# A change to a kernel

A Trainium2 kernel in raw Bass. Each change is traced through the code before it is run; then its result is given, and at the end why.

## The inputs

From the reference program:

~~~python
D_MODEL = 1024
BATCH = 1
SEQ = 512
DEPTH = 1
DEC_BATCH = 8
DEC_SEQ = 8
PAST_LEN = 1024
PAGE_SIZE = 128
MIX_WIDTH = D_MODEL
ATTN_WIDTH = MIX_WIDTH // 2
LRU_WIDTH = MIX_WIDTH - ATTN_WIDTH
N_HEADS = 4
V_DIM = ATTN_WIDTH // N_HEADS
QK_DIM = V_DIM // 2
N_LRU_BLOCKS = 8
LRU_BLOCK = LRU_WIDTH // N_LRU_BLOCKS
CONV_W = 4
LRU_C = 8.0
IN_WIDTH = 3 * ATTN_WIDTH + 2 * LRU_WIDTH
N_GROUPS = 4
EXPERTS_PER_GROUP = 8
N_EXPERTS = N_GROUPS * EXPERTS_PER_GROUP
TOP_K = 2
D_EXPERT = D_MODEL // 4
Q_BLOCK = 128
LN_EPS = 1e-5
DEEPNORM_ALPHA = (2 * DEPTH) ** 0.25
DEEPNORM_BETA = (8 * DEPTH) ** -0.25
kernel_name = 'hymba_diffattn_rglru_hmoe_step'
F32 = jnp.float32
~~~

The reference program's inputs, by name, type and shape:

~~~text
x_prompt: float32 [1, 512, 1024]
x_sample: float32 [8, 8, 1024]
cache_k: float32 [1, 80, 128, 4, 128]
cache_v: float32 [1, 80, 128, 4, 128]
state_h: float32 [1, 8, 512]
state_conv: float32 [1, 8, 3, 512]
page_table: int32 [8, 8]
w_in: float32 [1, 1024, 2560]
lambda_q1: float32 [1, 64]
lambda_k1: float32 [1, 64]
lambda_q2: float32 [1, 64]
lambda_k2: float32 [1, 64]
subln_g: float32 [1, 128]
conv_w: float32 [1, 4, 512]
conv_b: float32 [1, 512]
w_rg_a: float32 [1, 8, 64, 64]
b_rg_a: float32 [1, 8, 64]
w_rg_x: float32 [1, 8, 64, 64]
b_rg_x: float32 [1, 8, 64]
lru_lambda: float32 [1, 512]
w_out: float32 [1, 1024, 1024]
ln1_g: float32 [1, 1024]
ln1_b: float32 [1, 1024]
w_group_router: float32 [1, 1024, 4]
b_group_router: float32 [1, 4]
w_expert_router: float32 [1, 1024, 32]
b_expert_router: float32 [1, 32]
w_gate_e: float32 [1, 32, 1024, 256]
w_up_e: float32 [1, 32, 1024, 256]
w_down_e: float32 [1, 32, 256, 1024]
ln2_g: float32 [1, 1024]
ln2_b: float32 [1, 1024]
~~~

## The kernel

This version passes the check below. Parts that the changes do not touch are left out, as marked.

~~~python
from contextlib import ExitStack
import concourse.bass as bass
from concourse import mybir
F32, I32 = mybir.dt.float32, mybir.dt.int32
BF16, F16 = mybir.dt.bfloat16, mybir.dt.float16
ALU, ACT, AX = mybir.AluOpType, mybir.ActivationFunctionType, mybir.AxisListType
P = 128
D, SEQ, NB, SD, PAST, PAGE = 1024, 512, 8, 8, 1024, 128
NPG = PAST // PAGE
TS = NB * SD
T = SEQ + TS
NT = (T + P - 1) // P
KD = D // P
NH, W = 4, 512
IN_W = 5 * W
NBLK, BLK = 8, 64
HALF = T // 2
XSEG = SEQ + 3
SSEG = SD + 3
XLW = XSEG + NB * SSEG
NG, EPG, NE, FE = 4, 8, 32, 256
# ... lines 22 to 29 left out
NEXTRA = 2 * PAIRS - NE
# ... lines 31 to 35 left out
ALPHA, EPS, LRU_C = 2.0 ** 0.25, 1e-5, 8.0
LAM_INIT = 0.8 - 0.6
NEG = -1e30
GUW, DW = 2 * KD * FE, 2 * D
TILEW = GUW + DW
# ... lines 41 to 47 left out
A_BD = A_VN + NT * W
A_STG = A_BD + 2 * 4 * P
A_MSK = A_STG + 4 * W
A_WIN = 2 * 2 * TILEW
A_CAT = A_WIN + 2 * KD * W
A_KN = A_CAT + KD * T
A_QD = A_KN + NH * T
A_MOE = RING * 2 * TILEW
A_X1T = A_MOE
A_QZ = A_QD + NB * NH * 32
A_RT = A_X1T + KD * T
# ... lines 59 to 64 left out
def build(nc, A, O):
    es = ExitStack()
    with es:
        def sem(name):
            return es.enter_context(nc.semaphore(name))
        arena = es.enter_context(nc.sbuf_tensor("arena", [P, A_END], F32))
        ps = es.enter_context(nc.psum_tensor("ps", [P, 8, 512], F32))
        x1_dram = nc.dram_tensor("x1_rows", (2 * T, D), F32, kind="Internal").ap()
        y_rows = nc.dram_tensor("y_rows", (2 * T, D), F32, kind="Internal").ap()
        def area(at, *dims):
# ... lines 75 to 77 left out
            v = arena[:, at:at + n]
# ... lines 79 to 84 left out
        def small(*dims):
# ... lines 86 to 88 left out
            at = top[0]
            top[0] += n
            assert top[0] <= A_END, top[0]
            return area(at, *dims)
        rtop = [A_RT]
        def rtemp(*dims):
# ... lines 95 to 97 left out
            at = rtop[0]
            rtop[0] += n
            assert rtop[0] <= A_X, rtop[0]
            return area(at, *dims)
        xT = area(A_XT, KD, T)
        win = [area(A_WIN + i * KD * W, KD, W) for i in range(2)]
        xl = area(A_XL, 4, XLW)
        xc, rg, ig, th, hh = [area(A_LRU + i * 4 * T, 4, T) for i in range(5)]
        bd = area(A_BD, 2, 4, P)
        cat = area(A_CAT, KD, T)
        kTn = area(A_KN, NH, T)
        vn = area(A_VN, NT, W)
        qs = area(A_QZ, NH, SEQ)
        qd = area(A_QD, NB, NH, 32)
        x = area(A_X, NT, D)
        A_SPARE = A_X
        assert A_SPARE + TILEW <= A_LN + D
        lng, lnb = area(A_LN, D), area(A_LN + D, D)
        kstage = area(A_STG, 2, W)
        rows_in = area(A_STG + 2 * W, W)
        ends_out = area(A_BD, W)
        glr = area(A_PE, 4, T)
        osb = [area(A_STG + 2 * W, NH, P), area(A_STG, NH, P)]
        osq = area(A_STG + 3 * W, NH, P)
# ... lines 122 to 129 left out
        assert A_TMP + 8 * SEQ <= A_V1 and A_V1 + NPG * W <= A_VN and A_LRU + 20 * T <= A_VN
        def pages(*parts):
            return [area(at + g * W, W) for at, n in parts for g in range(n)]
        kpages = [pages((A_WIN + NPG * W, 8)), pages((A_QZ + NH * SEQ, 4), (A_V1 + NPG * W, 3), (A_BD + W, 1)), pages((A_WIN, 8))]
        vpages = [pages((A_V1, 8)), pages((A_V, 8)), pages((A_KN, 4), (A_VN, 4))]
        assert A_V1 + (NPG + 3) * W <= A_VN and 4 * W <= NH * T and A_QZ + NH * SEQ + 4 * W <= A_X
# ... lines 136 to 138 left out
        osm = [area(A_STG + i * P, P) for i in range(2)]
        oTs = area(A_STG + W, NB, 32)
        oTq = area(A_STG + 2 * W, NB, 32)
        oTr = area(A_STG + 3 * W, NB, 32)
        wout = area(A_WIN, KD, D)
        x1T = area(A_X1T, KD, T)
        xg = [area(A_MOE, D), area(A_MORE, D), area(A_MORE + D, D)]
        xTm = area(A_MOE + D, KD, P)
# ... lines 147 to 149 left out
        ysb = [area(at, D) for at in (A_MOE + 2 * D + 6 * P, A_MORE + 2 * D, A_MORE + 3 * D)]
        assert A_MOE + 2 * D + 6 * P + 2 * W <= A_MORE
# ... lines 152 to 164 left out
        sc = small(32)
# ... lines 166 to 179 left out
        wr, rbias = rtemp(KD, NG + NE), rtemp(NG + NE)
# ... lines 181 to 195 left out
        run, more, before, upto = rtemp(NE), rtemp(NE), rtemp(NE), rtemp(NE)
# ... lines 197 to 200 left out
        at = A_X1T + 2 * NT * P
        assert A_MOE + D <= at
        pairoh = area(at, 2 * NT, NPAIR)
        cmp8 = area(at + 2 * NT * NPAIR, 2 * NT, NPAIR)
        at += 4 * NT * NPAIR
        pairrow = area(at, NT * NPAIR).bitcast(F16).rearrange("p (n c) -> p n c", c=NPAIR)
        assert SPARE >= 2 * T
        at = A_RT - NEXTRA * (NE + 1)
        assert at >= A_MOE + 2 * D + 6 * P + 2 * W
        xsel, xexp = area(at, NEXTRA, NE), area(at + NEXTRA * NE, NEXTRA)
        assert RING == 3 and I_PREV < 48 and 2 * T // (CAP + 1) <= NEXTRA
        s_x = [sem(f"x_in{t}") for t in range(NT)]; s_win0 = sem("w_in_first_half"); s_win = [sem(f"w_in{i}") for i in range(2)]
        s_par = sem("params_in"); s_bdin = sem("gate_blocks_in"); s_pt = sem("page_table_in")
        s_cst = sem("constants"); s_ln1 = sem("ln1_and_lambdas_in"); s_rt = sem("router_in"); s_lc = sem("late_constants")
# ... lines 215 to 220 left out
        s_gelu = sem("gelu_done"); s_glm = sem("lru_gated")
# ... lines 222 to 225 left out
        s_sp = sem("prompt_scores"); s_mxp = sem("prompt_max"); s_exp = sem("prompt_exp")
        s_w = sem("prompt_weights"); s_wt = sem("weights_transposed"); s_wc = sem("wT_ready")
        s_pvp = sem("prompt_values"); s_oc = sem("o_copied"); s_var = sem("rms_in")
        s_rs = sem("rms_out"); s_on = sem("o_normed"); s_ot = sem("o_transposed"); s_oe = sem("o_in_cat")
        s_kin = [sem(f"keys_in{i}") for i in range(3)]; s_vin = [sem(f"values_in{i}") for i in range(3)]
        s_ktp = [sem(f"keys_transposed{i}") for i in range(2)]
        s_ktc = [sem(f"kT_bank{i}_read") for i in range(2)]
        s_qc = sem("query_block"); s_sc = sem("sample_scores"); s_mxs = sem("sample_max")
        s_exs = sem("sample_exp"); s_ptp = sem("probs_transposed"); s_pta = sem("pT_by_act"); s_ptd = sem("pT_by_dve")
        s_pvs = sem("sample_values"); s_os = sem("o_scaled"); s_cmb = sem("maps_combined"); s_oct = sem("combined_read")
        s_sq = sem("o_squared"); s_sqm = sem("square_sums"); s_srs = sem("sample_rms"); s_cat = sem("cat_done")
        s_wo = sem("w_out_in"); s_op = sem("merged"); s_opr = sem("merge_bank_read")
        s_mv = sem("ln_stats"); s_rstd = sem("ln_rstd"); s_x1 = sem("x1_ready")
        s_x1d = sem("x1_stored"); s_x1t = sem("x1_transposed"); s_x1e = [sem(f"x1T_half{i}") for i in range(2)]
        s_lgt = sem("logits_psum")
        s_ln2 = sem("ln2_params_in")
        s_re = sem("route_exp_in"); s_rx = sem("route_exp"); s_oh = sem("choice_onehots"); s_rk = sem("ranks_psum")
        s_ab = sem("slot_onehots"); s_tab = sem("slot_table_psum"); s_idx = sem("slot_table_ready"); s_xinfo = sem("further_experts"); s_info = sem("routing_done")
        s_wgu = [[sem(f"w_gate_up{i}_{u}") for u in range(2)] for i in range(RING)]
        s_wd = [[sem(f"w_down{i}_{u}") for u in range(2)] for i in range(RING)]
        s_wsp = sem("spare_slot_weights");
        s_gi = sem("gather_index"); s_gx = [sem(f"rows_gathered{i}") for i in range(RING)]; s_xt = sem("rows_transposed")
        s_xa = sem("xTm_half0"); s_xd = sem("xTm_half1")
# ... lines 249 to 258 left out
        def rows(t):
            return P if t < NT - 1 else TS
# ... lines 261 to 264 left out
        for i in range(NT - 1):
            n = min(NH, W // ((i + 1) * P))
# ... lines 267 to 272 left out
        def full_rounds(engine, further=0):
# ... lines 274 to 278 left out
        def _(sp):
            def load_x(t):
                if t < NT - 1:
                    sp.dma_start(x[:, t, :], A["x_prompt"][0, t * P:(t + 1) * P, :]).then_inc(s_x[t], 16)
                else:
                    sp.dma_start(x[0:TS, t, :], A["x_sample"].rearrange("b s d -> (b s) d")).then_inc(s_x[t], 16)
            def load_w(n, cols, done):
                src = w_in[:, ORDER[n] * W:(ORDER[n] + 1) * W].rearrange("(k p) n -> p k n", p=P)
                sp.dma_start(win[n % 2][:, :, cols], src[:, :, cols]).then_inc(done, 16)
# ... lines 288 to 294 left out
            for n in range(1, len(ORDER)):
                if n >= 2:
                    sp.wait_ge(s_pj, [4, 8, 20][n - 2])
                load_w(n, slice(0, W), s_win[n % 2])
# ... lines 299 to 301 left out
            def keys(b):
                at = [sp.value_load(ptab[0:1, bass.ds(b * NPG + g, 1)], min_val=0, max_val=n_phys - 1) for g in range(NPG)]
# ... lines 304 to 307 left out
                elif b == 2:
                    sp.wait_ge(s_pj, 33)
                else:
                    sp.wait_ge(s_ktp[1], 4 * (b - 2))
                for g in range(NPG):
                    sp.dma_start(kpages[b % 3][g], ck[bass.ds(at[g] * PAGE, PAGE), :]).then_inc(s_kin[b % 3], 16)
            for b in range(NB):
                keys(b)
            wo = A["w_out"][0].rearrange("(k p) n -> p k n", p=P)
            sp.wait_ge(s_ktp[1], 4 * (NB - 2))
            sp.dma_start(wout[:, 0:KD // 2, :], wo[:, 0:KD // 2, :]).then_inc(s_wo, 16)
            sp.wait_ge(s_ktp[1], 4 * (NB - 1))
            sp.dma_start(wout[:, KD // 2:, :], wo[:, KD // 2:, :]).then_inc(s_wo, 16)
            wg = A["w_gate_e"][0].rearrange("e d f -> (e d) f")
            wu = A["w_up_e"][0].rearrange("e d f -> (e d) f")
            wd = A["w_down_e"][0].rearrange("e f d -> (e f) d")
            def load_gate_up(e, at, done):
                sp.dma_start(arena[:, at:at + GUW // 2], wg[bass.ds(e * D, D), :].rearrange("(p k) f -> p (k f)", p=P)).then_inc(done, 16)
                sp.dma_start(arena[:, at + GUW // 2:at + GUW], wu[bass.ds(e * D, D), :].rearrange("(p k) f -> p (k f)", p=P)).then_inc(done, 16)
            def load_down(e, at, done):
                sp.dma_start(area(at, 2, D), wd[bass.ds(e * FE, FE), :].rearrange("(a p) d -> p a d", p=P)).then_inc(done, 16)
            sp.wait_ge(s_cat, 1)
            sp.wait_ge(s_out, 16 * 6)
            sp.wait_ge(s_kout[0], 16 * 3)
            sp.wait_ge(s_kout[1], 16 * 2)
            for slot in range(RING):
                if slot == RING - 1:
                    sp.wait_ge(s_op, NT)
                for u in range(2):
                    at = (2 * slot + u) * TILEW
                    load_gate_up(2 * slot + u, at, s_wgu[slot][u])
                    load_down(2 * slot + u, at + GUW, s_wd[slot][u])
# ... lines 340 to 370 left out
            with sp.Fori(ROUND0 - 2, sp.value_load(info[0:1, I_PREV:I_PREV + 1], min_val=ROUND0 - 1, max_val=ROUNDS - 1)) as prev:
# ... lines 372 to 377 left out
            sp.dma_start(x[0:TS, NT - 1, :], x1_dram[SEQ:T]).then_inc(s_ln2, 16)
# ... lines 379 to 386 left out
            for t in range(NT):
# ... lines 388 to 390 left out
                else:
                    sp.dma_start(O["y_sample"].rearrange("b s d -> (b s) d"), out2[0:TS, t, :]).then_inc(s_res, 16)
            sp.wait_ge(s_res, 16 * NT)
        @block.gpsimd
        def _(q):
# ... lines 396 to 401 left out
            g.affine_select(out=ident, in_=ident, compare_op=ALU.not_equal, fill=1.0, base=0,
                            pattern=[[-1, P]], channel_multiplier=1).then_inc(s_cst, 1)
            g.memset(rows_in, 0.0).then_inc(s_cst, 1)
            q.wait_ge(s_cst, 2)
            q.dma_start(rows_in[0:4, :], A["conv_w"][0]).then_inc(s_par, 16)
            for at, name in ((4, "conv_b"), (7, "lru_lambda")):
                q.dma_start(rows_in[at:at + 1, :], A[name][0:1, :]).then_inc(s_par, 16)
            for at, name in ((5, "b_rg_a"), (6, "b_rg_x")):
                q.dma_start(rows_in[at:at + 1, :], A[name].rearrange("o n b -> o (n b)")).then_inc(s_par, 16)
# ... lines 411 to 430 left out
            g.memset(nhalf, -0.5).then_inc(s_cst, 1)
            cv = A["cache_v"][0].rearrange("n s h d -> (n s) (h d)")
            n_phys = A["cache_v"].shape[1]
            def values(b, ready):
                at = [q.value_load(ptab[0:1, bass.ds(b * NPG + g, 1)], min_val=0, max_val=n_phys - 1) for g in range(NPG)]
                ready()
                for g_ in range(NPG):
                    q.dma_start(vpages[b % 3][g_], cv[bass.ds(at[g_] * PAGE, PAGE), :]).then_inc(s_vin[b % 3], 16)
# ... lines 439 to 448 left out
            q.dma_start(O["v_sample"][0].rearrange("b s h d -> (b s) (h d)"), vn[0:TS, NT - 1, :]).then_inc(s_out, 16)
# ... lines 450 to 461 left out
            def query(b):
                q.wait_ge(s_sc, b)
                q.wait_ge(s_cst, 3)
                g.tensor_copy(qcur, qd[:, b, :, :] if isinstance(b, int) else
                              arena[:, bass.ds(A_QD + b * (NH * 32), NH * 32)].rearrange("p (h c) -> p h c", h=NH)).then_inc(s_qc, 1)
# ... lines 467 to 470 left out
            g.affine_select(out=tri, in_=tri, compare_op=ALU.is_gt, fill=0.0, base=0, pattern=[[1, P]], channel_multiplier=-1).then_inc(s_lc, 1)
            g.iota(io128i, pattern=[[1, P]], base=0, channel_multiplier=0).then_inc(s_lc, 1)
            g.iota(toki, pattern=[[P, NT]], base=0, channel_multiplier=1).then_inc(s_lc, 1)
            g.tensor_copy(qcur, qd[:, 0, :, :]).then_inc(s_qc, 1)
            def tails_free():
                q.wait_ge(s_pvp, len(STEPS))
                q.wait_ge(s_dc, 2)
# ... lines 478 to 487 stand in the diff
            q.wait_ge(s_idx, 1)
            q.wait_ge(s_x1d, 32 * NT)
            def gather(slot, j):
                if isinstance(j, int):
                    q.sem_inc(s_gi, 1)
                    rows_at = idx[:, j:j + 1]
                else:
# ... lines 495 to 498 left out
                q.indirect_dma_start(out=xg[slot], out_offset=None, in_=x1_dram, in_offset=bass.IndirectOffsetOnAxis(ap=rows_at, axis=0),
                                     bounds_check=2 * T - 1, oob_is_err=False).then_inc(s_gx[slot], 16)
# ... lines 501 to 505 left out
            def store(r, slot):
# ... lines 507 to 518 left out
                q.indirect_dma_start(out=y_rows, out_offset=bass.IndirectOffsetOnAxis(ap=rows_at, axis=0), in_=ysb[slot], in_offset=None,
                                     bounds_check=2 * T - 1, oob_is_err=False).then_inc(s_yd[slot], 16)
# ... lines 521 to 531 left out
            with q.Fori(1, last_full(0)) as prev:
# ... lines 533 to 552 left out
        def _(pe):
            mm, tr = nc.tensor.matmul, nc.tensor.transpose
            pe.wait_ge(s_cst, 1)
            def x_transpose(t):
                pe.wait_ge(s_x[t], 16)
                for half in range(2):
                    if t:
                        pe.wait_ge(s_xe[half], t)
                    for kk in range(4):
                        k = 4 * half + kk
                        last = tr(ps[:, 4 + half, kk * P:kk * P + rows(t)], x[0:rows(t), t, k * P:(k + 1) * P], ident[0:rows(t), 0:rows(t)])
# ... lines 564 to 579 left out
            for n, c in enumerate(ORDER[:-1]):
                if n:
                    pe.wait_ge(s_win[n % 2], 16 * (n // 2 + 1) + (0 if n % 2 else 32))
                if c != V_:
                    for m in range(4):
                        b = bank_free()
                        if n == 0 and m == 0:
                            for h in range(2):
                                if h == 0:
                                    pe.wait_ge(s_win0, 16)
                                    for half in range(2):
                                        pe.wait_ge(s_xe[half], FIRST_X)
                                else:
                                    for t in range(FIRST_X, NT):
                                        x_transpose(t)
                                    for half in range(2):
                                        pe.wait_ge(s_xe[half], NT)
                                for k in range(KD):
                                    last = mm(ps[:, b + h, 0:HALF], win[0][:, k, 0:P], xT[:, k, h * HALF:(h + 1) * HALF], start=k == 0, stop=k == KD - 1)
                        if n == 0 and m == 1:
                            pe.wait_ge(s_win[0], 48)
                        for k in range(KD if n or m else 0):
                            for h in range(2):
                                last = mm(ps[:, b + h, 0:HALF], win[n % 2][:, k, m * P:(m + 1) * P], xT[:, k, h * HALF:(h + 1) * HALF],
                                          start=k == 0, stop=k == KD - 1)
# ... lines 605 to 610 left out
                else:
                    for t in range(NT):
                        b = bank_free()
                        for k in range(KD):
                            if t < NT - 1:
                                last = mm(ps[:, b, :], xT[:, k, t * P:(t + 1) * P], win[n % 2][:, k, :], start=k == 0, stop=k == KD - 1)
                            else:
                                for h in range(2):
                                    last = mm(ps[h * TS:(h + 1) * TS, b + h, 0:W // 2], xT[:, k, t * P:T], win[n % 2][:, k, h * W // 2:(h + 1) * W // 2],
                                              start=k == 0, stop=k == KD - 1)
# ... lines 621 to 625 left out
                if c == Q:
                    pe.wait_ge(s_bdin, 64)
                    for t in range(4):
                        pe.wait_ge(s_xc, t + 1)
                        for a in range(2):
                            b = bank_free()
                            for h in range(2):
                                last = mm(ps[:, b + h, 0:HALF], bd[:, a, t, :], xc[:, t, h * HALF:(h + 1) * HALF], start=True, stop=True)
# ... lines 634 to 637 left out
            def gate_half(c):
# ... lines 639 to 643 left out
                for k in range(KD):
                    last = mm(ps[:, 5, 0:HALF], win[0][:, k, m * P:(m + 1) * P], xT[:, k, h * HALF:(h + 1) * HALF], start=k == 0, stop=k == KD - 1)
# ... lines 646 to 652 left out
            def scores(n):
# ... lines 654 to 657 left out
                for j, h in enumerate(heads):
                    for m in range(2):
                        half = slice(64 * m, 64 * m + 64)
                        last = mm(ps[:, 2 * (n % 2) + m, j * w:(j + 1) * w], qs[half, h, i * P:(i + 1) * P], kTn[half, h, 0:w], start=True, stop=True)
                last.then_inc(s_sp, 1)
            def transposes(n):
# ... lines 664 to 667 left out
                for kt in range(len(heads) * (i + 1)):
                    last = tr(ps[:, 4, kt * P:(kt + 1) * P], wdiff[n % 2][:, kt * P:(kt + 1) * P], ident)
                last.then_inc(s_wt, 1)
            def values(n):
# ... lines 672 to 675 left out
                for j, h in enumerate(heads):
                    for kt in range(i + 1):
                        at = j * (i + 1) + kt
                        last = mm(ps[:, 6, h * P:(h + 1) * P], wT[n % 2][:, at * P:(at + 1) * P], vn[:, kt, h * P:(h + 1) * P],
                                  start=kt == 0, stop=kt == i)
# ... lines 681 to 700 left out
            def keys_transpose(b, u, g, first=False):
                if g == 0:
                    pe.wait_ge(s_kin[b % 3], 16 * NPG * (b // 3 + 1))
                if not (first and g < 2):
                    pe.wait_ge(s_ktc[g % 2], 4 * b + g // 2)
                for h in range(NH):
                    last = tr(ps[:, 3 + g % 2, h * P:(h + 1) * P], kpages[b % 3][g][:, h * P:(h + 1) * P], ident)
                last.then_inc(s_ktp[g % 2], 1)
            def sample_scores(b):
# ... lines 710 to 713 left out
                pe.wait_ge(s_cst, 3)
                for c in range(3):
                    for h in range(NH):
                        last = mm(ps[32 * h:32 * h + 32, c, 0:384], qcur[:, h, :], kT[:, h, c * 384:(c + 1) * 384], start=True, stop=True)
                last.then_inc(s_sc, 1)
            def probs_transpose(b, u, grp):
                k0, k1 = ((0, 4), (4, 8), (8, 9))[grp]
                if grp == 0:
                    pe.wait_ge(s_exs, b + 1)
                if grp == 2:
                    pe.wait_ge(s_pta, 2 * b + 1)
# ... lines 725 to 764 stand in the diff
                keys_transpose(0, 0, g, True)
            o_transpose(pe, NT - 2)
            pe.wait_ge(s_dc, 2)
            sample_scores(0)
            pe.wait_ge(s_oe, NT - 1)
# ... lines 770 to 783 stand in the diff
                    if t:
                        pe.wait_ge(s_x1e[half], t)
                    for kk in range(4):
                        k = 4 * half + kk
                        last = tr(ps[:, 4 + half, kk * P:kk * P + rows(t)], x[0:rows(t), t, k * P:(k + 1) * P], ident[0:rows(t), 0:rows(t)])
                    last.then_inc(s_x1t, 1)
            def logits(t):
                if t == 0:
                    pe.wait_ge(s_rt, 64)
                for h in range(2):
                    pe.wait_ge(s_x1e[h], t + 1)
# ... lines 795 to 809 stand in the diff
                else:
# ... lines 811 to 823 stand in the diff
            def keep_running(n):
                for _ in range(n):
                    mm(ps[:, 7, :], ident, area(A_RT, W), start=True, stop=True)
            keep_running(7)
            pe.wait_ge(s_oh, 1)
            for t in range(NT):
                mm(ps[:, 1, 0:NE], ones16, counts[:, t * NE:(t + 1) * NE], start=t == 0, stop=t == NT - 1)
            for b in (0, 3):
                mm(ps[:, b, 0:NT * NE], tri16, counts, start=True, stop=False)
                for t in range(1, NT):
                    last = mm(ps[:, b, t * NE:NT * NE], ones16, counts[:, 0:(NT - t) * NE], start=False, stop=b == 0 and t == NT - 1)
                if b == 0:
                    last.then_inc(s_rk, 1)
            for t in range(NT):
                last = mm(ps[:, 3, t * NE:(t + 1) * NE], ones16[0:1, :], exp64[0:1, :], start=False, stop=t == NT - 1)
            last.then_inc(s_rk, 1)
            keep_running(5)
            for n in range(2 * NT):
                pe.wait_ge(s_ab, n // NT + 1)
                last = mm(ps[:, 2, 0:NPAIR], posoh[:, n, :], pairrow[:, n, :], start=n == 0, stop=n == 2 * NT - 1)
            last.then_inc(s_tab, 1)
            keep_running(5)
            def rows_transpose(r, slot):
                pe.wait_ge(s_gx[slot], 16 * r + 16)
                for half in range(2):
                    for kk in range(4):
                        k = 4 * half + kk
                        last = tr(ps[:, 2 + half, kk * P:(kk + 1) * P], xg[slot].rearrange("p (c k) -> p k c", k=KD)[:, k, :], ident)
                    last.then_inc(s_xt, 1)
            rows_transpose(0, 0)
            def pair(r, slot):
# ... lines 855 to 858 left out
                at = [A_SPARE if spare and u == 0 else (2 * slot + u) * TILEW for u in range(2)]
                for u in range(2):
# ... lines 861 to 864 left out
                    gu = area(at[u], 2, KD, FE)
                    pe.wait_ge(s_info, 1)
                    for k in range(KD):
                        for fh in range(2):
                            last = mm(ps[fh * 64:fh * 64 + 64, u, 0:256], xTm[:, k, u * CAP:(u + 1) * CAP], gu[:, :, k, fh * P:(fh + 1) * P],
                                      start=k == 0, stop=k == KD - 1)
# ... lines 871 to 881 left out
                dn = [area(at[u] + GUW, 2, D) for u in range(2)]
# ... lines 883 to 885 left out
                for fh in range(2):
                    for dh in range(2):
                        for u in range(2):
                            last = mm(ps[u * 64:u * 64 + 64, 5 + dh, :], hT[u][:, fh * CAP:(fh + 1) * CAP], dn[u][:, fh, dh * W:(dh + 1) * W],
# ... lines 890 to 895 left out
            with pe.Fori(2, full) as r:
# ... lines 897 to 902 left out
            for _ in range(10):
                mm(ps[:, 7, :], ident, diag[:, 0:4, :].rearrange("p a b -> p (a b)"), start=True, stop=True)
            for t in range(DVE_SUMS, NT):
# ... lines 906 to 909 left out
                for h in range(2):
                    for k in range(2):
                        last = mm(ps[0:r, 2 * (t % 2) + h, :], diag[0:r, k * NT + t, 0:r], yg[0:r, t, k, h * W:(h + 1) * W], start=k == 0, stop=k == 1)
                last.then_inc(s_yw, 1)
        @block.scalar
        def _(act):
            a = nc.scalar
            def x_half(t, half, dst, src_sem, count, done):
                act.wait_ge(src_sem, count)
                a.copy(dst[:, 4 * half:4 * half + 4, t * P:t * P + rows(t)],
                       ps[:, 4 + half, :].rearrange("p (k c) -> p k c", k=4)[:, :, 0:rows(t)]).then_inc(done, 1)
# ... lines 921 to 923 left out
            act.dma_start(ptab[0:1, 0:NB * NPG], A["page_table"].rearrange("b n -> (b n)").unsqueeze(0)).then_inc(s_pt, 16)
# ... lines 925 to 932 left out
            for m in range(4):
                act.wait_ge(s_cst, 3)
# ... lines 935 to 965 left out
            for t in range(NT):
                act.wait_ge(s_cst, 3)
# ... lines 968 to 971 left out
                else:
                    for h in range(2):
                        a.copy(vn[0:TS, t, h * W // 2:(h + 1) * W // 2], ps[h * TS:(h + 1) * TS, b + h, 0:W // 2]).then_inc(s_pev[(unit + t) % 2], 1)
# ... lines 975 to 979 left out
            a.activation(sc[:, 4:6], sc[:, 0:2], ACT.Exp).then_inc(s_lex, 1)
# ... lines 981 to 1002 left out
            def o_out(i):
                act.wait_ge(s_ot, i + 1)
                a.activation(cat[:, 0:NH, i * P:(i + 1) * P], ps[:, 7, :].rearrange("p (h c) -> p h c", h=NH), ACT.Copy,
# ... lines 1006 to 1036 left out
                    gelu()
                if tile_ended(n, 3) is not None:
                    o_out(tile_ended(n, 3))
            act.wait_ge(s_sp, len(STEPS))
            act.dma_start(wr[:, :, 0:NG], A["w_group_router"][0].rearrange("(k p) g -> p k g", p=P)).then_inc(s_rt, 16)
            act.dma_start(wr[:, :, NG:NG + NE], A["w_expert_router"][0].rearrange("(k p) g -> p k g", p=P)).then_inc(s_rt, 16)
            act.dma_start(rbias[:, 0:NG], A["b_group_router"][0:1, :].to_broadcast([P, NG])).then_inc(s_rt, 16)
            act.dma_start(rbias[:, NG:NG + NE], A["b_expert_router"][0:1, :].to_broadcast([P, NE])).then_inc(s_rt, 16)
# ... lines 1045 to 1050 stand in the diff
                act.wait_ge(s_ktp[0], 4 * b + g // 2 + 1)
                act.wait_ge(s_sc, b)
                a.copy(kT[:, :, g * P:(g + 1) * P], ps[:, 3, :].rearrange("p (h c) -> p h c", h=NH)).then_inc(s_ktc[0], 1)
            def sample(b, u, last=False):
                if not last:
                    keys_out(b + 1, 0)
                act.wait_ge(s_mxs, b + 1)
                act.wait_ge(s_glm, 1)
                a.activation(pes[u].rearrange("p (c k) j -> p c (k j)", c=3), ps[:, 0:3, 0:384], ACT.Exp,
                             bias=coef[:, u:u + 1], accum_out=coef[:, 2 + u:3 + u]).then_inc(s_exs, 1)
                if not last:
                    keys_out(b + 1, 2)
# ... lines 1063 to 1078 stand in the diff
            def x1_half(t):
                x_half(t, 1, x1T, s_x1t, 2 * t + 2, s_x1e[1])
            for t in range(1, NT):
                x1_half(t - 1)
                for k in range(2):
                    act.dma_start(x1_dram[k * T + (t - 1) * P:k * T + t * P, :], x[:, t - 1, :]).then_inc(s_x1d, 16)
            act.wait_ge(s_x1, NT)
            for k in range(2):
                act.dma_start(x1_dram[k * T + SEQ:k * T + T, :], x[0:TS, NT - 1, :]).then_inc(s_x1d, 16)
# ... lines 1088 to 1110 left out
            with act.Fori(1, full) as r:
# ... lines 1112 to 1123 left out
        def _(dve):
            v = nc.vector
            cnt = [0]
            def link(ins):
                cnt[0] += 1
                ins.then_inc(s_ch, 1)
                dve.wait_ge(s_ch, cnt[0])
            def x_half(t, dst, src_sem, count, done):
                dve.wait_ge(src_sem, count)
                v.tensor_copy(dst[:, 0:4, t * P:t * P + rows(t)],
                              ps[:, 4, :].rearrange("p (k c) -> p k c", k=4)[:, :, 0:rows(t)]).then_inc(done, 1)
# ... lines 1135 to 1139 left out
            dve.wait_ge(s_cst, 3)
# ... lines 1141 to 1147 left out
            for m in range(4):
# ... lines 1149 to 1156 left out
                op, osmp = xc[:, m, 0:SEQ], xc[:, m, SEQ:T].rearrange("p (b s) -> p b s", s=SD)
# ... lines 1158 to 1188 left out
            link(v.tensor_reduce(sc[:, 0:1], lamv[:, 0, :], AX.X, ALU.add))
            link(v.tensor_reduce(sc[:, 1:2], lamv[:, 2, :], AX.X, ALU.add))
# ... lines 1191 to 1199 left out
            link(v.tensor_reduce(sc[:, 6:7], sel0, AX.X, ALU.add))
            link(v.tensor_reduce(sc[:, 7:8], sel1, AX.X, ALU.add))
# ... lines 1202 to 1211 left out
            a0 = rg[:, :, SEQ:T].rearrange("p t (b s) -> p t b s", s=SD)[:, :, :, 0]
            u0 = ig[:, :, SEQ:T].rearrange("p t (b s) -> p t b s", s=SD)[:, :, :, 0]
            link(v.tensor_tensor(th[:, :, 0:NB], a0, prm[:, :, 8:16], ALU.mult))
            link(v.tensor_tensor(u0, u0, th[:, :, 0:NB], ALU.add))
            link(v.tensor_scalar(a0, a0, 0.0, None, ALU.mult))
            for t in range(4):
                link(v.tensor_tensor_scan(cat[:, 4 + t, :], rg[:, t, :], ig[:, t, :], 0.0, ALU.mult, ALU.add))
            v.tensor_copy(ends[:, :, 0:1], cat[:, 4:8, SEQ - 1:SEQ])
            v.tensor_copy(ends[:, :, 1:9], cat[:, 4:8, SEQ:T].rearrange("p t (b s) -> p t b s", s=SD)[:, :, :, SD - 1])
# ... lines 1221 to 1225 left out
            link(v.tensor_tensor(sc[:, 8:9], sc[:, 5:6], sc[:, 4:5], ALU.subtract))
            link(v.tensor_scalar(sc[:, 8:9], sc[:, 8:9], -LAM_INIT, None, ALU.add))
            link(v.scalar_tensor_tensor(out=sc[:, 9:10], in0=sc[:, 7:8], scalar=sc[:, 8:9], in1=sc[:, 6:7], op0=ALU.mult, op1=ALU.add))
# ... lines 1229 to 1237 left out
            def weights_(n):
# ... lines 1239 to 1245 left out
                link(v.tensor_scalar(r[:, 1, :], r[:, 1, :], sc[:, 8:9], None, ALU.mult))
# ... lines 1247 to 1277 left out
            v.tensor_tensor(cat[:, 4:8, :], cat[:, 4:8, :], glr, ALU.mult).then_inc(s_glm, 1)
            dve.wait_ge(s_pvp, len(STEPS))
            link(v.tensor_copy(kT[:, :, PAST:PAST + TS], kTn[:, :, SEQ:T]))
            link(v.memset(kT[:, :, PAST + TS:], 0.0))
# ... lines 1282 to 1285 left out
                step[0] += 1
                ins.then_inc(s_sch, 1)
                dve.wait_ge(s_sch, PER * b + (step[0] - 1) % PER + 1)
            def keys_out(b, g):
                dve.wait_ge(s_ktp[1], 4 * b + g // 2 + 1)
                dve.wait_ge(s_sc, b)
                v.tensor_copy(kT[:, :, g * P:(g + 1) * P], ps[:, 4, :].rearrange("p (h c) -> p h c", h=NH)).then_inc(s_ktc[1], 1)
            def combined_out(b):
# ... lines 1294 to 1299 stand in the diff
                new = ps[:, 2, 256:384]
                v.tensor_tensor(new, new, bigm[:, bass.ds(56 - 8 * b, P)], ALU.add).then_inc(s_msk, 1)
                dve.wait_ge(s_msk, b + 1)
                dve.wait_ge(s_cst, 3)
                v.tensor_reduce(coef[:, u:u + 1], ps[:, 0:3, 0:384], AX.XY, ALU.max, negate=True).then_inc(s_mxs, 1)
# ... lines 1305 to 1315 stand in the diff
                dve.wait_ge(s_exs, b + 1)
                chain(b, v.reciprocal(sc[:, 10 + u:11 + u], coef[:, 2 + u:3 + u]))
# ... lines 1318 to 1335 stand in the diff
            dve.wait_ge(s_sqm, 1)
            link(v.tensor_scalar(oTr.rearrange("p b c -> p (b c)"), ps[:, 6, 0:NB * 32], 1.0 / P, EPS, ALU.mult, ALU.add))
            v.reciprocal(oTr, oTr).then_inc(s_sq, 1)
            dve.wait_ge(s_srs, 1)
            link(v.tensor_tensor(oTs, oTs, oTr, ALU.mult))
            dve.wait_ge(s_oe, NT - 1)
            link(v.tensor_scalar(cat[:, 0:NH, SEQ:T].rearrange("p h (b s) -> p b h s", s=SD),
                                 oTs.rearrange("p b (h s) -> p b h s", s=SD), g08[:, 0:1], None, ALU.mult))
            dve.sem_inc(s_cat, 1)
            def stats(t, done):
# ... lines 1346 to 1349 left out
                v.tensor_scalar(pw[0:r, t:t + 1], mv[0:r, t, 1:2], EPS, None, ALU.add).then_inc(done, 1)
# ... lines 1351 to 1353 left out
            link(v.tensor_scalar(valid, tokf, float(T), None, ALU.is_lt))
            link(v.tensor_tensor(tokf, tokf, valid, ALU.mult))
            for k in range(2):
                link(v.tensor_scalar(slotrow[:, k * NT:(k + 1) * NT], tokf, -1.0, float(SPARE - k * T), ALU.mult, ALU.add))
# ... lines 1358 to 1360 left out
            v.tensor_copy(ones16, ones)
            v.tensor_copy(tri16, tri)
            link(v.tensor_scalar(capt, io128f[:, 0:MOREQ], 1.0, float(CAP), ALU.add, ALU.mult))
            link(v.tensor_scalar(pairt, io128f[:, 0:NPAIR - 1], 1.0, float(P), ALU.add, ALU.mult))
            link(v.tensor_copy(info[:, I_TAB:I_TAB + NE - TAB0], io128f[:, TAB0:NE]))
            link(v.memset(L, 0.0))
            link(v.memset(pw, 1.0))
# ... lines 1368 to 1380 stand in the diff
                if t:
                    x_half(t - 1, x1T, s_x1t, 2 * (t - 1) + 1, s_x1e[0])
                xt = x[0:r, t, :]
                link(v.scalar_tensor_tensor(out=xt, in0=xt, scalar=mv[0:r, t, 0:1], in1=lng[0:r, :], op0=ALU.subtract, op1=ALU.mult))
                dve.wait_ge(s_rstd, t + 1)
                v.scalar_tensor_tensor(out=xt, in0=xt, scalar=pw[0:r, t:t + 1], in1=lnb[0:r, :], op0=ALU.mult, op1=ALU.add).then_inc(s_x1, 1)
            x_half(NT - 1, x1T, s_x1t, 2 * NT - 1, s_x1e[0])
# ... lines 1388 to 1390 left out
            link(v.tensor_tensor(L[0:TS, NT - 1, :], psl[0:TS, NT - 1, :], rbias[0:TS, :], ALU.add))
# ... lines 1392 to 1395 left out
            def first_max(src, n, out_max, onehot, tmp, first):
# ... lines 1397 to 1400 left out
                link(v.tensor_reduce(first, tmp, AX.X, ALU.min))
                link(v.tensor_tensor(onehot, tmp, over(first, n), ALU.is_equal))
# ... lines 1403 to 1478 left out
            with dve.Fori(0, pairs) as j:
# ... lines 1480 to 1493 left out
            link(v.tensor_scalar(x[:, 0:DVE_SUMS, :], x[:, 0:DVE_SUMS, :], ALPHA, None, ALU.mult))
# ... lines 1495 to 1509 left out
            for t in range(NT):
# ... lines 1511 to 1516 left out
                else:
                    dve.wait_ge(s_yw, t - DVE_SUMS + 1)
                    link(v.scalar_tensor_tensor(out=x[0:r, t, :], in0=x[0:r, t, :], scalar=ALPHA,
# ... lines 1520 to 1531 left out
_OUTS = [('y_prompt', (1, SEQ, D)), ('y_sample', (NB, SD, D)),
         ('k_prompt', (1, 1, SEQ, NH, P)), ('v_prompt', (1, 1, SEQ, NH, P)),
         ('h_prompt', (1, 1, W)), ('conv_prompt', (1, 1, 3, W)),
         ('k_sample', (1, NB, SD, NH, P)), ('v_sample', (1, NB, SD, NH, P)),
         ('h_sample', (1, NB, W)), ('conv_sample', (1, NB, 3, W))]
# ... lines 1537 to 1552 left out
~~~

## The check

Each version is built for the chip and then run in the instruction-level simulator with its race detector on. The run must end, and the outputs must be finite and agree with the reference within bounds. A version can fail by a data race, a semaphore race, a deadlock, NaN or inf, wrong values, a read of memory that it has not written, or a refusal by the build. The simulator fills memory that was never written with NaN and refuses most reads of bytes that still belong to an earlier tile.

## Change 1, to the kernel above

~~~diff
--- before.py
+++ after.py
@@ -478,10 +478,10 @@
                 q.wait_ge(s_out, 16 * 6)
             values(2, tails_free)
             query(1)
+            query(2)
             for b in range(3, NB):
                 values(b, lambda: q.wait_ge(s_pvs, b - 2))
-                query(b - 1)
-            query(NB - 1)
+                query(b)
             for t in range(NT):
                 q.wait_ge(s_mv, t + 1)
                 g.tensor_tensor(pw[:, t:t + 1], pw[:, t:t + 1], nhalf[:, 0:1], ALU.pow).then_inc(s_rstd, 1)
@@ -725,40 +725,37 @@
                 for kt in range(k0, k1):
                     last = tr(ps[:, 5 + grp % 2, (kt - k0) * P:(kt - k0 + 1) * P], pes[u][:, kt, :], ident)
                 last.then_inc(s_ptp, 1)
-            def sample_values(b, u, k0, k1):
-                if k0 == 0:
-                    pe.wait_ge(s_vin[b % 3], 16 * NPG * (b // 3 + 1))
-                    pe.wait_ge(s_pta, 2 * b + 2)
-                    pe.wait_ge(s_ptd, b + 1)
-                for kt in range(k0, k1):
+            def sample_values(b, u):
+                pe.wait_ge(s_vin[b % 3], 16 * NPG * (b // 3 + 1))
+                pe.wait_ge(s_pta, 2 * b + 2)
+                pe.wait_ge(s_ptd, b + 1)
+                for kt in range(9):
                     for h in range(NH):
                         v = vpages[b % 3][kt][:, h * P:(h + 1) * P] if kt < 8 else vn[:, NT - 1, h * P:(h + 1) * P]
                         last = mm(ps[32 * h:32 * h + 32, 7, 0:P], pT[:, kt, 32 * h:32 * h + 32], v, start=kt == 0, stop=kt == 8)
-                if k1 == 9:
-                    last.then_inc(s_pvs, 1)
+                last.then_inc(s_pvs, 1)
             def combine(b, u):
                 pe.wait_ge(s_os, b + 1)
                 if not (isinstance(b, int) and b == 0):
                     pe.wait_ge(s_oct, b)
                 mm(ps[:, 7, 256:288], osm[u], sel, start=True, stop=True).then_inc(s_cmb, 1)
             def sample(b, u, first=False, last=False):
+                if not last:
+                    keys_transpose(b + 1, 1 - u, 0)
+                    keys_transpose(b + 1, 1 - u, 1)
                 if not first:
-                    combine(b - 1, 1 - u)
+                    sample_values(b - 1, 1 - u)
                 if not last:
-                    for g in range(4):
-                        keys_transpose(b + 1, 1 - u, g)
+                    keys_transpose(b + 1, 1 - u, 2)
+                    keys_transpose(b + 1, 1 - u, 3)
                 probs_transpose(b, u, 0)
                 probs_transpose(b, u, 1)
                 if not last:
-                    keys_transpose(b + 1, 1 - u, 4)
-                    keys_transpose(b + 1, 1 - u, 5)
+                    for g in range(4, NPG):
+                        keys_transpose(b + 1, 1 - u, g)
                 probs_transpose(b, u, 2)
-                if not last:
-                    keys_transpose(b + 1, 1 - u, 6)
-                sample_values(b, u, 0, 5)
-                if not last:
-                    keys_transpose(b + 1, 1 - u, 7)
-                sample_values(b, u, 5, 9)
+                if not first:
+                    combine(b - 1, 1 - u)
                 if not last:
                     sample_scores(b + 1)
             for g in range(NPG):
@@ -770,14 +767,25 @@
             sample(0, 0, first=True)
             for b in range(1, NB - 1):
                 sample(b, b % 2)
-            sample(NB - 1, 1, last=True)
-            combine(NB - 1, 1)
+            def first_tile(done, ks):
+                pe.wait_ge(s_wo, done)
+                for h in range(2):
+                    for k in ks:
+                        last = mm(ps[:, 3 + h, :], cat[:, k, 0:P], wout[:, k, h * W:(h + 1) * W], start=k == 0, stop=k == KD - 1)
+                return last
+            sample_values(NB - 2, 0)
+            pe.wait_ge(s_glm, 1)
+            first_tile(16, range(KD // 2))
+            probs_transpose(NB - 1, 1, 0)
+            probs_transpose(NB - 1, 1, 1)
+            combine(NB - 2, 0)
+            probs_transpose(NB - 1, 1, 2)
+            first_tile(32, range(KD // 2, KD)).then_inc(s_op, 1)
+            sample_values(NB - 1, 1)
             def squares():
                 pe.wait_ge(s_lc, 5)
                 pe.wait_ge(s_sq, 1)
                 mm(ps[:, 6, 0:NB * 32], ones, oTq.rearrange("p b c -> p (b c)"), start=True, stop=True).then_inc(s_sqm, 1)
-            pe.wait_ge(s_wo, 32)
-            pe.wait_ge(s_glm, 1)
             def x1_transpose(t):
                 pe.wait_ge(s_x1, t + 1)
                 for half in range(2):
@@ -795,15 +803,18 @@
                 for k in range(KD):
                     last = mm(ps[0:rows(t), 6, t * 36:t * 36 + 36], x1T[:, k, t * P:t * P + rows(t)], wr[:, k, :], start=k == 0, stop=k == KD - 1)
                 last.then_inc(s_lgt, 1)
-            for t in range(NT):
+            for t in range(1, NT):
                 if t >= 2:
                     pe.wait_ge(s_opr, t - 1)
+                at = 2 * ((t - 1) % 2)
                 if t < NT - 1:
                     for h in range(2):
                         for k in range(KD):
-                            last = mm(ps[:, 2 * (t % 2) + h, :], cat[:, k, t * P:(t + 1) * P], wout[:, k, h * W:(h + 1) * W],
+                            last = mm(ps[:, at + h, :], cat[:, k, t * P:(t + 1) * P], wout[:, k, h * W:(h + 1) * W],
                                       start=k == 0, stop=k == KD - 1)
-                        if h == 0 and t == 0:
+                            if h == 0 and t == 1 and k == 3:
+                                combine(NB - 1, 1)
+                        if h == 0 and t == 1:
                             squares()
                         if h == 0 and t >= 2:
                             logits(t - 2)
@@ -811,13 +822,12 @@
                     pe.wait_ge(s_cat, 1)
                     for k in range(KD):
                         for h in range(2):
-                            last = mm(ps[h * TS:(h + 1) * TS, 2 * (t % 2) + h, :], cat[:, k, t * P:T], wout[:, k, h * W:(h + 1) * W],
+                            last = mm(ps[h * TS:(h + 1) * TS, at + h, :], cat[:, k, t * P:T], wout[:, k, h * W:(h + 1) * W],
                                       start=k == 0, stop=k == KD - 1)
                 last.then_inc(s_op, 1)
                 if t == NT - 1:
                     logits(t - 2)
-                if t:
-                    x1_transpose(t - 1)
+                x1_transpose(t - 1)
             logits(NT - 2)
             x1_transpose(NT - 1)
             logits(NT - 1)
@@ -1045,6 +1055,7 @@
             def probs(b, grp):
                 act.wait_ge(s_ptp, 3 * b + grp + 1)
                 act.wait_ge(s_cst, 3)
+                act.wait_ge(s_pvs, b)
                 k0, k1 = ((0, 4), None, (8, 9))[grp]
                 a.copy(pT[:, k0:k1, :], ps[:, 5, 0:(k1 - k0) * P].rearrange("p (k c) -> p k c", c=P)).then_inc(s_pta, 1)
             def keys_out(b, g):
@@ -1063,16 +1074,14 @@
                 probs(b, 0)
                 if not last:
                     keys_out(b + 1, 4)
+                    keys_out(b + 1, 6)
                 probs(b, 2)
-                if not last:
-                    keys_out(b + 1, 6)
             for g in range(0, NPG, 2):
                 keys_out(0, g)
             o_out(NT - 2)
             sample(0, 0)
-            with act.Fori(0, NB // 2 - 1) as jb:
-                sample(2 * jb + 1, 1)
-                sample(2 * jb + 2, 0)
+            for b in range(1, NB - 1):
+                sample(b, b % 2)
             sample(NB - 1, 1, last=True)
             act.wait_ge(s_sq, 2)
             a.activation(oTr, oTr, ACT.Sqrt).then_inc(s_srs, 1)
@@ -1294,6 +1303,10 @@
                 dve.wait_ge(s_cmb, b + 1)
                 dve.wait_ge(s_cst, 3)
                 v.tensor_copy(arena[:, bass.ds(A_STG + W + 32 * b, 32)], ps[:, 7, 256:288]).then_inc(s_oct, 1)
+            def normalised(b, u):
+                dve.wait_ge(s_pvs, b + 1)
+                dve.wait_ge(s_cst, 3)
+                v.tensor_scalar(osm[u], ps[:, 7, 0:P], sc[:, 10 + u:11 + u], None, ALU.mult).then_inc(s_os, 1)
             def sample(b, u, first=False, last=False):
                 dve.wait_ge(s_sc, b + 1)
                 dve.wait_ge(s_cst, 3)
@@ -1305,11 +1318,11 @@
                 if not last:
                     keys_out(b + 1, 1)
                 if not first:
-                    combined_out(b - 1)
+                    normalised(b - 1, 1 - u)
                 if not last:
                     keys_out(b + 1, 3)
                 dve.wait_ge(s_ptp, 3 * b + 2)
-                dve.wait_ge(s_cst, 3)
+                dve.wait_ge(s_pvs, b)
                 v.tensor_copy(pT[:, 4:8, :], ps[:, 6, :].rearrange("p (k c) -> p k c", c=P)).then_inc(s_ptd, 1)
                 if not last:
                     keys_out(b + 1, 5)
@@ -1318,18 +1331,17 @@
                 chain(b, v.tensor_tensor(sc[:, 10 + u:11 + u], sc[:, 10 + u:11 + u], sc[:, 9:10], ALU.mult))
                 if not last:
                     keys_out(b + 1, 7)
-                dve.wait_ge(s_pvs, b + 1)
-                dve.wait_ge(s_cst, 3)
-                v.tensor_scalar(osm[u], ps[:, 7, 0:P], sc[:, 10 + u:11 + u], None, ALU.mult).then_inc(s_os, 1)
+                if not first:
+                    combined_out(b - 1)
             for g in range(1, NPG, 2):
                 keys_out(0, g)
                 if g == 1:
                     norm(NT - 2)
             sample(0, 0, first=True)
-            with dve.Fori(0, NB // 2 - 1) as jb:
-                sample(2 * jb + 1, 1)
-                sample(2 * jb + 2, 0)
+            for b in range(1, NB - 1):
+                sample(b, b % 2)
             sample(NB - 1, 1, last=True)
+            normalised(NB - 1, 1)
             combined_out(NB - 1)
             dve.wait_ge(s_oct, NB)
             v.tensor_tensor(oTq, oTs, oTs, ALU.mult).then_inc(s_sq, 1)
@@ -1368,13 +1380,14 @@
             for t in range(NT):
                 r = rows(t)
                 dve.wait_ge(s_op, t + 1)
+                at = 2 * ((t - 1) % 2) if t else 3
                 if t < NT - 1:
                     link(v.scalar_tensor_tensor(out=x[0:r, t, :], in0=x[0:r, t, :], scalar=ALPHA,
-                                                in1=ps[0:r, 2 * (t % 2):2 * (t % 2) + 2, :].rearrange("p a b -> p (a b)"), op0=ALU.mult, op1=ALU.add))
+                                                in1=ps[0:r, at:at + 2, :].rearrange("p a b -> p (a b)"), op0=ALU.mult, op1=ALU.add))
                 else:
                     for h in range(2):
                         xh = x[0:r, t, h * W:(h + 1) * W]
-                        link(v.scalar_tensor_tensor(out=xh, in0=xh, scalar=ALPHA, in1=ps[h * TS:(h + 1) * TS, 2 * (t % 2) + h, :],
+                        link(v.scalar_tensor_tensor(out=xh, in0=xh, scalar=ALPHA, in1=ps[h * TS:(h + 1) * TS, at + h, :],
                                                     op0=ALU.mult, op1=ALU.add))
                 dve.sem_inc(s_opr, 1)
                 stats(t, s_mv)
~~~

### Trace

1. Hunks in diff order.
- Pool: `query(2)` moves ahead of `values(3)`, then `query(b)` follows `values(b)`. Touches `qcur`, s_sc, s_qc, s_pvs.
- PE `sample`: `sample_values(b - 1)` now runs inside sample b, and `combine(b - 1)` moves near its end. Touches banks 3 to 7, pT, s_pvs, s_os, s_oct, s_cmb.
- PE tail: `first_tile` writes banks 3 and 4 from cat and wout, waiting s_wo at 16 and then 32. `combine(NB - 1, 1)` moves into merge tile 1.
- PE merge: tiles 1 to 4 at banks `2 * ((t - 1) % 2)`.
- ACT: s_pvs wait in `probs`, `keys_out(b + 1, 6)` earlier, loop unrolled.
- DVE: `normalised` split out, `combined_out` moved to the end of sample, loop unrolled, one s_cst wait replaced by s_pvs.
- DVE merge: tile 0 reads banks 3 and 4.

2. Pool order. Can the queue block itself? `query(2)` waits s_sc 2, set by scores(1) at the end of PE sample(0). `values(3)` waits s_pvs 1, from sample_values(0) in PE sample(1). `query(3)` waits s_sc 3 from scores(2), at the end of PE sample(1), and feeds scores(3) in sample(2). For b = 7, `values(7)` waits s_pvs 5, from sample(5), and `query(7)` is needed at the end of sample(6). Each producer comes earlier, so there is no cycle.

3. Middle trip, b = 3, for deadlock. PE transposes keys 4/0 and 4/1 (s_ktc at 16), runs values(2) (s_pta 6, s_ptd 3), transposes groups 2 and 3 (s_ktc 17), and then needs s_exs 4. ACT does keys_out(4,0) and Exp after s_mxs 4, then keys_out(4,2). DVE does max, keys_out(4,1), normalised(2) on s_pvs 3, and keys_out(4,3). PE groups 4 to 7 need s_ktc 18 and 19; the last ones come from ACT keys_out(4,4) after probs(3,0) and DVE keys_out(4,5) after s_ptp 11. ACT's early keys_out(4,6) needs PE group 6, issued before `probs_transpose(b, u, 2)`. PE group 2 waits s_pta 7 from probs(3,0). All counts meet.

4. pT and osm. May probs(b) overwrite pT while values(b-1) reads it? Both writers wait `s_pvs, b`, whose increment sits on the last matmul of values(b-1). That holds at b = 0 (no reader), 3 and 7. `osm[u]` is rewritten by normalised(b) in DVE sample(b+1), after combined_out(b-2) waited s_cmb b-1. `sc[:, 10 + u:11 + u]` alternates, so normalised(b-1) still sees its own reciprocal.

5. Bank 7. PE values(b-1) waits s_vin, `s_pta` 2b and `s_ptd` b. DVE sample(b-1) increments s_ptd to b before its final `combined_out(b - 2)`, which reads `ps[:, 7, 256:288]`. The key transposes wait `s_ktc[1]` 4(b+1), set by keys_out(b,7), also before that read. So does anything printed order the read before the new write to columns 0:128 of the same bank? The next s_oct wait is in `combine(b - 1)`, later. The waits of `sample_scores` are left out. The byte ranges are disjoint, yet the Trainium skill's PSUM page asks for ordering by bank and quadrant. By program position, scores and two key transposes lie between, so an actual overlap is unlikely. This is a possible bank fault.

6. The same place in the tail: values(7) waits s_ptd 8, ahead of `combined_out(6)`. The second half of `first_tile` stands between. Same standing as step 5.

7. Tail wout. SP issues `wout[:, 0:KD // 2, :]` after s_ktp[1] reaches 24, with `.then_inc(s_wo, 16)`. It waits only `s_ktp[1], 4 * (NB - 1)` = 28 and issues `wout[:, KD // 2:, :]`, also onto s_wo. Nothing waits for the first transfer before the second goes out. The 28th increment is keys_transpose(6,7), in PE sample(5).

8. The new PE line is `pe.wait_ge(s_wo, done)` with done = 16, after sample(6). By then PE itself has given s_ktp[1] 28, so both transfers may be in flight. Can 16 mean something other than "first half landed"? Each transfer gives its increments engine by engine, and the Trainium skill's DMA page says two DMAs in flight on one semaphore can fill each other's counts; completion is not FIFO per issuing engine. For instance, 12 increments of the first plus 4 of the second satisfy the wait while part of `wout[:, 0:4, :]` is still old key data.

9. Is there another closing line? The removed code waited only `s_wo, 32`, the total, where the mix does not matter. The new consumer `first_tile(16, range(KD // 2))` reads k = 0..3 straight away, and between that wait and the transfers PE has no wait about wout. Elsewhere the code gives a partial load its own semaphore: `s_win0` for the first P columns of win[0]. Here the partial count is ambiguous on every schedule, since SP's second issue is ordered neither after this wait nor after the first transfer's increments.

10. Remaining tail. Is bank 3 or 4 free for tile 0? That depends on reads of keys_out(7,6) and (7,7); the scores waits are left out, but scores(7) must follow those copies to be correct. Groups k = 0..3 and 4..7 keep start at k = 0 and stop at k = 7 in separate banks, and nothing else writes them between. cat rows 0..3 were covered by `s_oe, NT - 1`, and rows 4..7 by s_glm.

11. Merge tiles. Tile 1 uses banks 0,1 after s_exs 8 was waited in probs_transpose(7). Tile 2 uses 2,3 after s_opr 1 (tile 0 read). Tile 3 uses 0,1 after s_opr 2, and tile 4 uses 2,3 after s_opr 3. DVE `at` gives 3, 0, 2, 0, 2, which matches. x1_transpose(0) reuses bank 4 after s_x1 1, behind DVE's read. `combine(NB - 1, 1)` precedes `squares()`, so s_sq 1 is reachable.

12. Weighing. The exchange of phases is sound in counts and operands. Two weak spots remain: bank 7 is ordered only by timing as far as printed lines show, which a detector may or may not report. The s_wo wait at 16 with two unordered 16-increment DMAs is an ambiguous wait whatever the timing. The forecast is that the check stops on the semaphore race at s_wo, with the bank 7 data race as the alternative.

Verdict before the run: it fails with a semaphore race (chance of passing: 10 in 100).

### Result

The version failed with a data race.

~~~text
PsumBankConflict: PSUM bank conflict (core 0): PE WRITE(ps) and the earlier DVE READ(ps) both use PSUM bank 7, partitions 0-31, and nothing orders them: the earlier instruction is DVE instruction #239 and engine PE is only synchronized with DVE instructions through #238.
Prior Instruction I-7201 : DVE TensorCopy wait:S[constants]>=3 out=[dt.float32@arena_set+22656:[[53180, 128], [1, 32]]] in=[dt.float32@ps_set+3840:[[4096, 128], [1, 32]]]  update:S[combined_read]++1
Current Instruction I-4273 :  PE Matmult wait:S[pT_by_dve]>=2 out=[dt.float32@ps_set+3584:[[4096, 32], [1, 128]]] in=[dt.float32@arena_set:[[53180, 128], [1, 128]], dt.float32@arena_set+11520:[[53180, 128], [1, 32]]] start_tensor_calc=True stop_tensor_calc=False tile_size=(128, 32) tile_position=(0, 0) 
~~~

## Trying a fix

Step 5 found it: the DVE copy with `combined_read`++ is `combined_out(0)`; the PE Matmult waiting `pT_by_dve` >= 2 opens `sample_values(1)` in bank 7. It needs `s_oct` at b, which covers step 6. Steps 7 to 9's `s_wo` overlap needs SP to wait for 16.

~~~diff
--- before.py
+++ after.py
@@ -318,4 +318,5 @@
             sp.dma_start(wout[:, 0:KD // 2, :], wo[:, 0:KD // 2, :]).then_inc(s_wo, 16)
             sp.wait_ge(s_ktp[1], 4 * (NB - 1))
+            sp.wait_ge(s_wo, 16)
             sp.dma_start(wout[:, KD // 2:, :], wo[:, KD // 2:, :]).then_inc(s_wo, 16)
             wg = A["w_gate_e"][0].rearrange("e d f -> (e d) f")
@@ -727,4 +728,5 @@
                 last.then_inc(s_ptp, 1)
             def sample_values(b, u):
+                pe.wait_ge(s_oct, b)
                 pe.wait_ge(s_vin[b % 3], 16 * NPG * (b // 3 + 1))
                 pe.wait_ge(s_pta, 2 * b + 2)
~~~

Before values(b), `combined_out(b - 1)` has raised `s_oct` to b; its `combine(b - 1)` stands earlier in the PE queue, for b = 7 too, so no cycle arises. On SP the second transfer's increments now follow the first 16, which makes the wait at 16 unambiguous. The remaining risk is bank 3 or 4 under `first_tile`, whose release likely rests on left-out waits of `sample_scores`. A pass is likely. Chance of passing: 85 in 100.

The patched version passed the check.

The pass confirms the two waits together; neither was tested alone, nor was the patched version run on a chip. The `s_oct` wait cures the bank 7 conflict and makes `combine`'s own `s_oct` wait redundant. "needs SP to wait for 16" is too strong: a second semaphore, as with `s_win0`, would also do. The SP wait gives up overlap of the two `wout` transfers. The try's guess that the release of banks 3 and 4 rests on left-out waits is not needed. Ahead of `first_tile`, `sample_values(6)` waits `s_pta` at 14, which ACT raises after `keys_out(7, 6)` has read bank 3. With the patch it also waits `s_oct` at 6, which DVE raises after `keys_out(7, 7)` has read bank 4.

## Why change 1 failed

The deciding rule is the check's, and the Trainium skill's PSUM page agrees: order two engines by bank and quadrant, disjoint columns included. Before the change, `combined_out(b - 1)` stood ahead of the pT copy whose increment `sample_values(b)` awaited. On a chip an overlap raises an error and can corrupt the read. For `s_wo`, an uncounted increment must follow the wait or the counted increments.

The trace in hindsight. Step 5 reached the exact pair, then ranked it down: "an actual overlap is unlikely." Timing was taken as weakening a conflict that the check judges by ordering. The scores and key transposes do lie between, but they do not order the read. The printed waits of the key transposes ask for no count raised after it. The scores waits are left out, but the message shows PE synchronized with DVE only through #238, the instruction before the read. Step 6 gave the tail pair, `combined_out(6)` and values(7), the same weak standing; the same patched line covers it. Step 12's "may or may not report" had no support.

The bank 7 pair is also met first: PE `sample(2)` comes long before the `s_wo` wait in the tail, so step 12's ranking was wrong even if both faults are real. Steps 7 to 9 on `s_wo` agree with the DMA page, and the patched version mends that place too. The failing run stopped before it, so no run shows whether the check would have reported it.

To carry over. When a PSUM read is moved behind the instruction whose increment the next writer of that bank and quadrant on another engine awaits, look for another wait, already there or added, that covers the read. Where none exists, treat it as a certain conflict under the check, and rank faults by where they are first met.
